# A change to a kernel

A Trainium2 kernel in Tile. Each change is traced through the code before it is run; then its result is given, and at the end why.

## The inputs

From the reference program:

~~~python
D_MODEL = 2048
BATCH = 1
SEQ = 512
DEPTH = 1
POOL_WINDOWS = (2, 4, 8, 16)
POOL_GROUPS = 4
POOL_GROUP_DIM = D_MODEL // 16
POOL_WIDTH = POOL_GROUPS * POOL_GROUP_DIM
GDN_HEAD_DIM = 128
GDN_HEADS = (3 * D_MODEL // 8) // GDN_HEAD_DIM
GDN_WIDTH = GDN_HEADS * GDN_HEAD_DIM
GDN_CONV = 4
GDN_CHUNK = 64
LRU_BLOCK_DIM = 128
LRU_WIDTH = D_MODEL - POOL_WIDTH - GDN_WIDTH
LRU_BLOCKS = LRU_WIDTH // LRU_BLOCK_DIM
LRU_CONV = 4
LRU_C = 8.0
IN_SIZES = (POOL_WIDTH, GDN_WIDTH, GDN_WIDTH, GDN_WIDTH, GDN_WIDTH, GDN_HEADS, GDN_HEADS, LRU_WIDTH, LRU_WIDTH)
IN_COLS = POOL_WIDTH + 4 * GDN_WIDTH + 2 * GDN_HEADS + 2 * LRU_WIDTH
D_FF = 3 * D_MODEL
FFN_CONV = 3
EPS = 1e-6
kernel_name = 'hymba_pool_gdn_rglru_convffn'
_drawn_inputs = setup_inputs
def setup_inputs(seed: int = 0) -> dict:
    key = jax.random.key(seed)
    ks = jax.random.split(key, 24)
    f32 = jnp.float32
    L = DEPTH
    nrm = lambda k, shape, sc: jax.random.normal(k, shape, f32) * sc
    gain = lambda k, shape: 1.0 + 0.02 * jax.random.normal(k, shape, f32)
    dt = jnp.exp(jax.random.uniform(ks[8], (L, GDN_HEADS), f32, np.log(1e-3), np.log(1e-1)))
    a0 = jax.random.uniform(ks[17], (L, LRU_WIDTH), f32, 0.9, 0.999) ** (1.0 / LRU_C)
    return {
        'x': nrm(ks[0], (BATCH, SEQ, D_MODEL), 1.0),
        'norm1_w': gain(ks[1], (L, D_MODEL)),
        'w_in': nrm(ks[2], (L, D_MODEL, IN_COLS), D_MODEL ** -0.5),
        'pool_w': nrm(ks[3], (L, POOL_GROUPS, POOL_GROUP_DIM, POOL_GROUP_DIM), POOL_GROUP_DIM ** -0.5),
        'pool_b': nrm(ks[4], (L, POOL_GROUPS, POOL_GROUP_DIM), 0.01),
        'pool_scale': 0.5 + 0.05 * jax.random.normal(ks[5], (L, POOL_WIDTH), f32),
        'gdn_conv_w': nrm(ks[6], (L, GDN_CONV, 3 * GDN_WIDTH), GDN_CONV ** -0.5),
        'gdn_a_log': jnp.log(jax.random.uniform(ks[7], (L, GDN_HEADS), f32, 1.0, 16.0)),
        'gdn_dt_bias': dt + jnp.log(-jnp.expm1(-dt)),
        'gdn_norm_w': gain(ks[9], (L, GDN_HEAD_DIM)),
        'lru_conv_w': nrm(ks[10], (L, LRU_CONV, LRU_WIDTH), LRU_CONV ** -0.5),
        'lru_conv_b': nrm(ks[11], (L, LRU_WIDTH), 0.01),
        'lru_wa': nrm(ks[12], (L, LRU_BLOCKS, LRU_BLOCK_DIM, LRU_BLOCK_DIM), LRU_BLOCK_DIM ** -0.5),
        'lru_ba': nrm(ks[13], (L, LRU_WIDTH), 0.01),
        'lru_wx': nrm(ks[14], (L, LRU_BLOCKS, LRU_BLOCK_DIM, LRU_BLOCK_DIM), LRU_BLOCK_DIM ** -0.5),
        'lru_bx': nrm(ks[15], (L, LRU_WIDTH), 0.01),
        'lru_lambda': jnp.log(a0 / (1.0 - a0)),
        'w_out': nrm(ks[16], (L, D_MODEL, D_MODEL), D_MODEL ** -0.5),
        'norm2_w': gain(ks[18], (L, D_MODEL)),
        'ffn_up': nrm(ks[19], (L, D_MODEL, 2 * D_FF), D_MODEL ** -0.5),
        'ffn_conv_w': nrm(ks[20], (L, FFN_CONV, D_FF), FFN_CONV ** -0.5),
        'ffn_down': nrm(ks[21], (L, D_FF, D_MODEL), D_FF ** -0.5),
        'final_norm_w': gain(ks[22], (D_MODEL,)),
    }
def setup_inputs(seed=0):
    import zlib
    import numpy as np
    out = dict(_drawn_inputs(seed))
    spreads = {}
    factors = {'norm1_w': 3.662,
     'pool_b': 64.0,
     'gdn_norm_w': 6.837,
     'lru_conv_b': 2.936,
     'lru_ba': 64.0,
     'lru_bx': 64.0,
     'norm2_w': 11.508,
     'final_norm_w': 7.944,
     'pool_scale': 6.437}
    for name, (base, spread) in spreads.items():
        noise = np.random.default_rng([zlib.crc32(name.encode()), seed]).standard_normal(out[name].shape)
        drawn = base * np.exp(spread * noise) if base else spread * noise
        out[name] = __import__('jax').numpy.asarray(drawn.astype(out[name].dtype))
    for name, factor in factors.items():
        out[name] = (out[name] * factor).astype(out[name].dtype)
    return out
~~~

## The kernel

This version passes the check below. Parts that the changes do not touch are left out, as marked.

~~~python
from contextlib import ExitStack
import numpy as np
import concourse.bass as bass
import concourse.tile as tile
from concourse import mybir
F32 = mybir.dt.float32
F32R = mybir.dt.float32r
BF16 = mybir.dt.bfloat16
I32 = mybir.dt.int32
AF = mybir.ActivationFunctionType
ALU = mybir.AluOpType
AX = mybir.AxisListType
PSUM = bass.MemoryType.PSUM
DRAM = bass.MemoryType.DRAM
P = 128
S = 512
D = 2048
KT = D // P
NC = S // P
H = 6
NB = 6
NG = 4
WINS = (2, 4, 8, 16)
NFF = 48
EPS = 1e-6
NT = 11
NW = 4
_W = [("gcw", 72), ("lcw", 24), ("lcb", 6), ("lba", 6), ("lbx", 6), ("lam", 6), ("pb", 4), ("psc", 4),
      ("gnw", 1), ("fcw", 144), ("n2", 16), ("nf", 16)]
COL = {}
_o = 0
for _n, _w in _W:
    COL[_n] = _o
    _o += _w
NPRM = _o
U0, Q0, K0, V0, Z0, A0, XR0, GR0 = 0, 512, 1280, 2048, 2816, 3584, 3596, 4364
COL0 = {"u": U0, "q": Q0, "k": K0, "v": V0, "z": Z0, "xr": XR0, "gr": GR0}
ORDER = []
for _p, _u, _v in ((0, "xr0 gr0", "xr1 gr1 xr2"), (2, "gr2 xr3", "gr3 xr4 gr4"), (4, "xr5 gr5", "")):
    _l = [[(w[:2], int(w[2])) for w in t.split()] for t in (_u, _v)]
    ORDER += [("k", _p), ("k", _p + 1), ("q", _p), ("q", _p + 1)] + _l[0] + [("v", _p), ("v", _p + 1)] + _l[1]
ORDER += [("u", _g) for _g in range(NG)] + [("z", _h) for _h in range(H)]
UNITS = [(_k, _i, COL0[_k] + P * _i) for _k, _i in ORDER]
# ... lines 44 to 51 stand in the diff
INV_WAIT = 22.0
DOWN_GAP = 1.2
ND = 4
NWARM = 14
Y1, Y2, Y3 = 2.2, 2.8, 2.2
MANUAL = {mybir.EngineType.PE, mybir.EngineType.SP}
def bc(ap, n):
    return ap.unsqueeze(2).broadcast_to([ap.shape[0], ap.shape[1], n])
class Body:
    def __init__(self, tc, io):
        self.tc, self.nc, self.io = tc, tc.nc, io
        self.now, self.cos, self.polling = 0.0, [], False
    def spawn(self, gen):
        self.cos.append([self.now, gen])
        self.poll()
    def poll(self):
        if self.polling:
            return
        self.polling = True
        for co in list(self.cos):
            if co[0] <= self.now and co in self.cos:
# ... lines 73 to 91 left out
    def rsqrt(self, out, a, tag, n, iters=3):
# ... lines 93 to 96 left out
        nc.vector.tensor_scalar(y.bitcast(I32), t.bitcast(I32), -1, 0x5F3759DF, op0=ALU.mult, op1=ALU.add)
        for i in range(iters):
            nc.vector.scalar_tensor_tensor(out=t, in0=y, scalar=-0.5, in1=y, op0=ALU.mult, op1=ALU.mult)
            nc.vector.tensor_tensor(out=t, in0=t, in1=a, op=ALU.mult)
            nc.vector.scalar_tensor_tensor(out=out if i == iters - 1 else y, in0=t, scalar=1.5, in1=y,
                                           op0=ALU.add, op1=ALU.mult)
    def softplus(self, pool, out, x, n, tag, sign=1.0):
# ... lines 104 to 111 left out
        nc.vector.tensor_scalar(s, u, 2.0, None, op0=ALU.add)
# ... lines 113 to 116 left out
        for k in (15, 13, 11, 9, 7, 5, 3, 1):
            nc.vector.tensor_tensor(out=u, in0=u, in1=z, op=ALU.mult)
            nc.vector.tensor_scalar(u, u, 1.0 / k, None, op0=ALU.add)
        nc.vector.tensor_tensor(out=u, in0=u, in1=s, op=ALU.mult)
        nc.vector.tensor_scalar(ab, x, sign, 0.0, op0=ALU.mult, op1=ALU.max)
        nc.vector.scalar_tensor_tensor(out=out, in0=u, scalar=2.0, in1=ab, op0=ALU.mult, op1=ALU.add)
    def token_rstd(self, ssum, pool, tag, out):
        nc = self.nc
        n = ssum.shape[1] // P
        pt = self.aux.tile([P, S], F32, tag="aux", name=f"ps_{tag}")
        for c in range(n):
            nc.tensor.matmul(pt[:, c:c + 1], ssum[:, c * P:(c + 1) * P], self.ones[:, 0:1], start=True, stop=True)
            self.now += 0.43
        ms = pool.tile([P, n], F32, tag=f"ms{n}", name=f"ms_{tag}")
        nc.vector.tensor_scalar(ms, pt[:, 0:n], 1.0 / D, EPS, op0=ALU.mult, op1=ALU.add)
# ... lines 132 to 134 left out
        ps = self.aux.tile([P, S], F32, tag="aux", name=f"{tag}_ps")
        for c in range(n):
            self.mm_s(ps[:, c * P:(c + 1) * P], rt[:, c:c + 1].broadcast_to([P, P]), self.ident)
        nc.scalar.copy(out=out, in_=ps[:, 0:n * P])
        self.rtok = rt
    def prep(self, src, name, pre="w"):
        nc = self.nc
        raw = self.wp.tile([P, 1024], F32, tag="raw", name=f"raw_{name}", bufs=3)
        nc.sync.dma_start(out=raw, in_=src)
        pool, n = (self.wp, NW) if pre == "w" else (self.wd, ND)
        hi = pool.tile([P, 1024], F32R, tag=pre + "hi", name=f"hi_{name}", bufs=n)
        lo = pool.tile([P, 1024], F32R, tag=pre + "lo", name=f"lo_{name}", bufs=n)
        nc.scalar.copy(out=hi, in_=raw)
        nc.vector.tensor_tensor(out=lo, in0=raw, in1=hi.bitcast(F32), op=ALU.subtract)
        return hi, lo
    def prep_half(self, src, i, name):
        return self.prep(src[:, 8 * i:8 * i + 8, :].rearrange("p k c -> p (k c)"), f"{name}_{i}")
    def prep_unit(self, src, name):
        return [self.prep_half(src, i, name) for i in range(2)]
    def mm3(self, ps, hi, lo, sl, a, b, start, stop):
        nc = self.nc
        nc.tensor.matmul(ps, hi[:, sl], a, start=start, stop=False)
        nc.tensor.matmul(ps, hi[:, sl], b, start=False, stop=False)
        nc.tensor.matmul(ps, lo[:, sl], a, start=False, stop=stop)
    def gemm(self, units, ah, al, before=None):
        for kt in range(KT):
            if before is not None:
                before(kt)
            sl = slice((kt % 8) * P, (kt % 8) * P + P)
            for ps, wts in units:
                hi, lo = wts[kt // 8]
                self.mm3(ps, hi, lo, sl, ah[kt], al[kt], kt == 0, kt == KT - 1)
                self.step(3 * T_R)
    def prm(self, name, i=0):
        return self.prmt[:, COL[name] + i:COL[name] + i + 1]
    def square_into(self, ssum, x, pool, d, tag, bufs, eng):
        nc = self.nc
        if d == 0:
            nc.scalar.activation(ssum, x, AF.Square)
            return
        sq = pool.tile([P, ssum.shape[1]], F32, tag=tag, name=f"sq{d}", bufs=bufs)
        nc.scalar.activation(sq, x, AF.Square)
        eng.tensor_tensor(out=ssum, in0=ssum, in1=sq, op=ALU.add)
    def split(self, x, n, name, scale=None):
        nc = self.nc
        h = self.ap_.tile([P, S], F32R, tag=f"ah{n}", name=f"{name}h{n}")
        l = self.ap_.tile([P, S], F32R, tag=f"al{n}", name=f"{name}l{n}")
        if scale is None:
            nc.scalar.copy(out=h, in_=x)
            nc.vector.tensor_tensor(out=l, in0=x, in1=h.bitcast(F32), op=ALU.subtract)
        else:
            nc.scalar.activation(h, x, AF.Copy, scale=scale)
            nc.vector.scalar_tensor_tensor(out=l, in0=x, scalar=scale, in1=h.bitcast(F32),
                                           op0=ALU.mult, op1=ALU.subtract)
        return h, l
    def run(self):
        tc, nc, io = self.tc, self.nc, self.io
        with ExitStack() as ctx:
            pool = lambda name, **k: ctx.enter_context(tc.tile_pool(name=name, **k))
            self.cp = cp = pool("const", bufs=1)
            self.sm = pool("small", bufs=1)
            self.wp = pool("wts", bufs=1)
            self.ap_ = pool("acts", bufs=1)
            self.mm = pool("mm", bufs=4, space=PSUM)
            self.aux = pool("aux", bufs=4, space=PSUM)
            self.dr = pool("scratch", bufs=1, space=DRAM)
            ctx.enter_context(tc.manual_schedule(engines=MANUAL))
# ... lines 202 to 207 left out
    def psum(self, name):
        return self.mm.tile([P, S], F32, tag="mm", name=name)
    def auxt(self, name):
        return self.aux.tile([P, NC, P], F32, tag="aux", name=name)
    def tmp(self, name, shape=None, dt=F32):
        return self.tp.tile(shape or [P, S], dt, tag="t", name=name, bufs=NT)
    def parts(self, x, hi, lo):
        self.nc.scalar.copy(out=hi, in_=x)
        self.nc.vector.tensor_tensor(out=lo, in0=x, in1=hi.bitcast(F32), op=ALU.subtract)
    def in_phase(self):
        tc, nc, io = self.tc, self.nc, self.io
        with ExitStack() as ctx:
            pool = lambda name, **k: ctx.enter_context(tc.tile_pool(name=name, **k))
# ... lines 221 to 228 left out
            ah, al = [], []
            wts = {0: [], 1: []}
            wab = self.tmp("wab", [P, KT, 12])
            wab2 = [self.gp.tile([P, 8, P], F32R, tag=("LT", "T")[i], name=f"wab2_{i}", bufs=1) for i in range(2)]
            ssum = self.tmp("ssum1")
# ... lines 234 to 237 left out
            n1 = g1.tile([P, KT], F32, name="n1")
# ... lines 239 to 243 left out
            def x_tile(kt):
                xr = self.tmp(f"xraw{kt}")
                if kt == 0:
                    nc.sync.dma_start(out=wab, in_=io["w_ab"])
                nc.sync.dma_start(out=xr, in_=io["xT"][:, kt, :])
                if kt == 0:
                    nc.sync.dma_start(out=n1, in_=io["n1"])
                    for i, t in enumerate(wab2):
                        nc.scalar.copy(out=t[:, :, 0:12], in_=wab[:, 8 * i:8 * i + 8, :])
                        nc.vector.tensor_tensor(out=t[:, :, 12:24], in0=wab[:, 8 * i:8 * i + 8, :],
                                                in1=t[:, :, 0:12].bitcast(F32), op=ALU.subtract)
                h, l = self.split(xr, kt, "x", n1[:, kt:kt + 1])
                ah.append(h)
                al.append(l)
                self.square_into(ssum, xr, self.tp, kt, "t", NT, nc.gpsimd)
            x_tile(0)
            wts[0].append(self.prep_half(io["w_in"][0], 0, "in0"))
            x_tile(1)
            wts[1].append(self.prep_half(io["w_in"][1], 0, "in1"))
            for kt in range(KT):
                if kt + 2 < KT:
                    x_tile(kt + 2)
                if kt == 4:
                    wts[0].append(self.prep_half(io["w_in"][0], 1, "in0"))
                    wts[1].append(self.prep_half(io["w_in"][1], 1, "in1"))
                if kt == 12:
                    nc.sync.dma_start(out=self.cst, in_=io["cst"])
                    nc.sync.dma_start(out=self.prmt, in_=io["prm"])
                for t, a in enumerate((ah, al)):
                    nc.tensor.matmul(psab, wab2[kt // 8][:, kt % 8, :], a[kt], start=kt == 0 and t == 0,
                                     stop=kt == KT - 1 and t == 1)
                sl = slice((kt % 8) * P, (kt % 8) * P + P)
                for u in range(2):
                    hi, lo = wts[u][kt // 8]
                    self.mm3(first[u], hi, lo, sl, ah[kt], al[kt], kt == 0, kt == KT - 1)
                self.step(8 * T_R)
            del wts[0], wts[1]
            wts[2] = self.prep_unit(io["w_in"][2], "in2")
            wts[3] = self.prep_unit(io["w_in"][3], "in3")
            self.rstd = g1.tile([P, S], F32, name="rstd1b")
            self.rcnt = g1.tile([P, NG, 16], F32, name="rcnt")
            nc.sync.dma_start(out=self.rcnt, in_=io["rcnt"])
            self.spawn(self.gdn_gates(ssum, psab))
# ... lines 287 to 320 left out
    def start(self, n, ps):
        kind, i, _ = UNITS[n]
# ... lines 323 to 350 left out
    def gdn_gates(self, ssum, psab):
        nc, g1, io = self.nc, self.g1, self.io
# ... lines 353 to 358 left out
        nc.scalar.copy(out=abT, in_=psab)
# ... lines 360 to 369 left out
        t3 = lambda nm: g1.tile([P, NC, H], F32, name=nm)
        f2 = lambda t: t.rearrange("p c h -> p (c h)")
        beta, g, x, ea = t3("beta"), t3("g"), t3("gx"), g1.tile([P, 1, H], F32, name="ea")
# ... lines 373 to 397 left out
    def gdn_front(self, kind, h, ps):
# ... lines 399 to 423 left out
        sq = self.tmp(f"sq_{kind}{h}", [P, NC, P])
# ... lines 425 to 437 left out
            at = gp.tile([P, NC, P], F32, tag="at", name=f"at{h}", bufs=2)
# ... lines 439 to 454 left out
        for c in range(NC):
            nc.vector.scalar_tensor_tensor(out=ft[:, c, :], in0=pg[:, c, :], scalar=self.G[:, c, h:h + 1],
                                           in1=self.mask, op0=ALU.subtract, op1=ALU.min)
# ... lines 458 to 464 left out
        nc.scalar.copy(out=kbT, in_=pk)
# ... lines 466 to 475 left out
    def gdn_pair(self, p):
# ... lines 477 to 490 left out
        for j in range(31):
# ... lines 492 to 495 left out
            nc.gpsimd.tensor_tensor(out=tl[:, j + 1:32, 0:j + 1], in0=tl[:, j + 1:32, 0:j + 1], in1=t,
                                    op=ALU.subtract)
# ... lines 498 to 511 left out
        for h in hs:
            s = slice((h % 2) * NC, (h % 2 + 1) * NC)
            self.spawn(self.tri_inverse(h, LT[:, s, :], T[:, s, :], TT[:, s, :]))
    def tri_inverse(self, h, LT, T, TT):
        nc = self.nc
        for lev in (32, 64):
            px = self.auxt(f"ps_x{h}_{lev}")
            for c in range(NC):
                self.mm_s(px[:, c, :], LT[:, c, :], T[:, c, :])
            X = self.tmp(f"X{h}_{lev}", [P, NC, P])
            nc.scalar.copy(out=X, in_=px)
            yield 5.0
            py = self.auxt(f"ps_yt{h}_{lev}")
# ... lines 525 to 536 left out
    def gdn_scan(self, h):
# ... lines 538 to 540 left out
        TT, at, kbT, bv, kd, qT = hd["TT"], hd["at"], hd["kbT"], hd["bv"], hd["kd"], hd["q"]
        o = self.tmp(f"o{h}", [P, NC, P])
        mo = gp.tile([P, NC], F32, tag="mo", name=f"mo{h}", bufs=2)
        sq = self.tmp(f"sqo{h}", [P, NC, P])
        st = None
        small = lambda tag, nm: self.tp.tile([P, P], F32, tag=tag, name=nm, bufs=3 if tag == "st" else 2)
        for c in range(NC):
            if c == 0:
                r = bv[:, 0, :]
            else:
                a = self.auxt(f"ps_s{h}_{c}")
                self.mm_s(a[:, 0, :], kbT[:, c, :], st)
                self.mm_s(a[:, 1, :], qT[:, c * P:(c + 1) * P], st)
                r = small("r", f"r{h}_{c}")
                nc.vector.scalar_tensor_tensor(out=r, in0=a[:, 0, :], scalar=self.neG[:, c, h:h + 1], in1=bv[:, c, :],
                                               op0=ALU.mult, op1=ALU.add)
                o1 = small("o1", f"o1{h}_{c}")
                nc.scalar.activation(o1, a[:, 1, :], AF.Copy, scale=self.eG[:, c, h:h + 1])
                yield Y1
            b = self.auxt(f"ps_v{h}_{c}")
            self.mm_s(b[:, 0, :], TT[:, c, :], r)
            vn = small("vn", f"vn{h}_{c}")
            nc.scalar.copy(out=vn, in_=b[:, 0, :])
            yield Y2
            if c < NC - 1:
                d = self.auxt(f"ps_d{h}_{c}")
                self.mm_s(d[:, 0, :], kd[:, c, :], vn)
                st2 = small("st", f"st{h}_{c}")
                if c == 0:
                    nc.vector.tensor_copy(st2, d[:, 0, :])
                else:
                    nc.vector.scalar_tensor_tensor(out=st2, in0=st, scalar=self.eGl[:, c, h:h + 1], in1=d[:, 0, :],
                                                   op0=ALU.mult, op1=ALU.add)
                st = st2
            po = self.auxt(f"ps_o{h}_{c}")
# ... lines 576 to 578 left out
            else:
                nc.vector.tensor_tensor(out=o[:, c, :], in0=po[:, 0, :], in1=o1, op=ALU.add)
            nc.scalar.activation(sq[:, c, :], o[:, c, :], AF.Square, accum_out=mo[:, c:c + 1])
# ... lines 582 to 586 left out
        nc.vector.tensor_scalar(mo, mo, EPS, None, op0=ALU.add)
# ... lines 588 to 596 left out
        nc.scalar.activation(yt, pt.rearrange("p c d -> p (c d)"), AF.Copy, scale=self.prm("gnw"))
# ... lines 598 to 614 left out
    def lru_front(self, b, ps):
        nc, io = self.nc, self.io
        wl = self.tmp(f"wl{b}", [P, 2, P])
        nc.sync.dma_start(out=wl, in_=io["w_lru"][:, :, b, :])
        x1 = self.evac(ps, f"xr{b}")
        xc = self.tmp(f"xc{b}")
        self.conv(x1, xc, "lcw", b, 4, bias=self.prm("lcb", b))
# ... lines 622 to 627 left out
        for gi, bn in enumerate(("lba", "lbx")):
            pg = self.aux.tile([P, S], F32, tag="aux", name=f"ps_l{b}_{gi}")
            self.mm3(pg, w2[:, 0, :], w2[:, 1, :], slice(gi * P, gi * P + P), xh, xl, True, True)
            self.now += 3 * T_R
            t = self.tmp(f"lg{b}_{gi}")
            nc.scalar.activation(t, pg, AF.Sigmoid, bias=self.prm(bn, b))
            gates.append(t)
# ... lines 635 to 637 left out
        nc.scalar.activation(a, r, AF.Exp, scale=self.sc[:, b:b + 1])
        nc.scalar.activation(r, r, AF.Tanh, scale=self.nsc[:, b:b + 1])
        a2 = self.tmp(f"la2{b}")
        nc.gpsimd.tensor_tensor(out=a2, in0=a, in1=a, op=ALU.mult)
        nc.vector.scalar_tensor_tensor(out=a2, in0=a2, scalar=1.0, in1=r, op0=ALU.add, op1=ALU.mult)
# ... lines 643 to 646 left out
        nc.vector.tensor_tensor_scan(out=hh, data0=a, data1=i, initial=0.0, op0=ALU.mult, op1=ALU.add)
# ... lines 648 to 658 left out
    def pool_mixer(self, g, ps):
# ... lines 660 to 662 left out
        nc.sync.dma_start(out=wp, in_=self.io["w_pool"][:, g, :])
        u = self.evac(ps, f"u{g}")
        s, k = u, 1
        while k < win:
            s2 = self.tmp(f"pl{g}_{k}")
            nc.scalar.copy(out=s2[:, :k], in_=s[:, :k])
            nc.vector.tensor_tensor(out=s2[:, k:], in0=s[:, k:], in1=s[:, :S - k], op=ALU.add)
            s, k = s2, 2 * k
        d = self.tmp(f"pd{g}")
        nc.vector.scalar_tensor_tensor(out=d, in0=s, scalar=1.0 / win, in1=u, op0=ALU.mult, op1=ALU.subtract)
        nc.vector.tensor_tensor(out=d[:, :win], in0=s[:, :win], in1=self.rcnt[:, g, :win], op=ALU.mult)
        nc.vector.tensor_tensor(out=d[:, :win], in0=d[:, :win], in1=u[:, :win], op=ALU.subtract)
        w2 = self.tmp(f"wp2_{g}", [P, 2, P], F32R)
        self.parts(wp, w2[:, 0, :], w2[:, 1, :])
        dh, dl = self.tmp(f"pdh{g}", dt=F32R), self.tmp(f"pdl{g}", dt=F32R)
        self.parts(d, dh, dl)
        yield 9.0
        pp = self.aux.tile([P, S], F32, tag="aux", name=f"ps_p{g}")
        self.mm3(pp, w2[:, 0, :], w2[:, 1, :], slice(0, P), dh, dl, True, True)
        self.now += 3 * T_R
        y = self.gp.tile([P, S], F32, tag=("kT", "ft")[g % 2], name=f"y_pool{g}", bufs=2)
        nc.vector.tensor_scalar(y, pp, self.prm("pb", g), self.prm("psc", g), op0=ALU.add, op1=ALU.mult)
        self.y[g] = y
    def out_phase(self):
        tc, nc, io = self.tc, self.nc, self.io
        with ExitStack() as ctx:
            pool = lambda name, **k: ctx.enter_context(tc.tile_pool(name=name, **k))
            g2 = pool("g2", bufs=1)
            ep = self.ep = pool("ffn", bufs=1)
            def acc_tiles(src, nm):
                acc, acc2 = [], []
                for d in range(0, KT, 2):
                    t = ep.tile([P, 2, S], F32, tag=f"acc{d}", name=f"{nm}{d}")
                    nc.sync.dma_start(out=t, in_=src(d))
# ... lines 697 to 766 stand in the diff
            def load_g(j):
                q = j // G % 2
                raw = ep.tile([P, S], F32, tag=f"ea{2 + j % 2}", name=f"graw{j}")
                nc.sync.dma_start(out=raw, in_=gd[j])
                t = ep.tile([P, 2, S], F32R, tag=("r1", f"ea{j % 2}")[q], name=f"gs{j}", bufs=(2, 1)[q])
                nc.scalar.copy(out=t[:, 0, :], in_=raw)
                nc.vector.tensor_tensor(out=t[:, 1, :], in0=raw, in1=t[:, 0, :].bitcast(F32), op=ALU.subtract)
                gh[j], gl[j] = t[:, 0, :], t[:, 1, :]
            def down_weights(j0, i):
                return [self.prep(io["w_down"][j][:, 1024 * i:1024 * i + 1024], f"d{j}_{i}")
                        for j in range(j0, j0 + G)]
            for j in range(G):
                load_g(j)
            wd = down_weights(0, 0)
            acc, acc2 = acc_tiles(lambda d: x1d[:, d:d + 2, :], "accd")
            for j0 in range(0, NFF - G, G):
                for d in range(KT):
                    if d == 0:
                        nxt = down_weights(j0, 1)
                        for j in range(j0 + G, j0 + 2 * G):
# ... lines 787 to 790 left out
                    ps = self.aux.tile([P, S], F32, tag="aux", name=f"ps_d{j0}_{d}")
                    wsl = slice((d % 8) * P, (d % 8) * P + P)
                    for i in range(G):
                        hi, lo = wd[i]
                        self.mm3(ps, hi, lo, wsl, gh[j0 + i], gl[j0 + i], i == 0, i == G - 1)
                    self.step(3 * G * T_R)
                    nc.vector.tensor_tensor(out=acc[d], in0=acc[d], in1=ps, op=ALU.add)
                wd = nxt
            j0 = NFF - G
            wl = [wd, down_weights(j0, 1)]
            HS = S // 2
            NP, ND_ = (2, 6), 10
            s3 = g2.tile([P, 2, HS], F32, tag="ssum", name="ssum3")
            r3 = g2.tile([P, 2, HS], F32, tag="rstd", name="rstd3")
            pts, norm_row = {}, {}
            AFTER = 9
            def sums(t, parts, last=False):
                first = t not in pts
                if first:
                    pts[t] = self.mm.tile([P, S], F32, tag="mm", name=f"ps_n3_{t}")
                for i, q in enumerate(parts):
                    for c in range(HS // P):
                        nc.tensor.matmul(pts[t][:, c:c + 1], q[:, c * P:(c + 1) * P], self.ones[:, 0:1],
                                         start=first and i == 0 and c == 0, stop=last and i == len(parts) - 1,
                                         skip_group_check=True)
                        self.now += 0.21
            def finish(t, late):
                sl = slice(t * HS, (t + 1) * HS)
                for d in range(ND_, KT):
                    nc.scalar.activation(acc[d][:, sl], acc[d][:, sl], AF.Copy, scale=self.prm("nf", d))
                yield 4.0 if t == 0 else 0.5
                n = HS // P
                sums(t, late[-2:] + [s3[:, t, :]], last=True)
                pt = pts[t]
                ms = g2.tile([P, n], F32, tag=f"ms{n}", name=f"ms3_{t}", bufs=2)
                nc.vector.tensor_scalar(ms, pt[:, 0:n], 1.0 / D, EPS, op0=ALU.mult, op1=ALU.add)
# ... lines 827 to 832 left out
                nc.scalar.copy(out=r3[:, t, :], in_=ps[:, 0:HS])
                norm_row[t] = ps
            def scale(t, e):
                sl = slice(t * HS, (t + 1) * HS)
                a = acc[e][:, sl]
                if e < ND_:
                    nc.vector.scalar_tensor_tensor(out=a, in0=a, scalar=self.prm("nf", e), in1=norm_row[t][:, 0:HS],
                                                   op0=ALU.mult, op1=ALU.mult)
                else:
                    nc.gpsimd.tensor_tensor(out=a, in0=a, in1=r3[:, t, :], op=ALU.mult)
                if e % 2:
                    nc.sync.dma_start(out=io["outT"][:, e - 1:e + 1, sl], in_=acc2[e // 2][:, :, sl])
            for t in range(2):
                sl = slice(t * HS, (t + 1) * HS)
                late, ps8, n8 = [], {}, 8 if t == 0 else 0
                def part(d, i):
                    hi, lo = wl[d // 8][i]
                    wsl = slice((d % 8) * P, (d % 8) * P + P)
                    self.mm3(ps8[d][:, :HS], hi, lo, wsl, gh[j0 + i][:, sl], gl[j0 + i][:, sl], i == 0, i == G - 1)
                    self.step(3 * T_R * HS / S)
                def parts(ds):
                    for d in ds:
                        pl, tag = (self.mm, "mm") if d % 2 else (self.aux, "aux")
                        ps8[d] = pl.tile([P, S], F32, tag=tag, name=f"ps_e{t}_{d}")
                        part(d, 0)
                    for d in ds:
                        for i in range(1, G):
                            part(d, i)
                        a = acc[d][:, sl]
                        nc.vector.tensor_tensor(out=a, in0=a, in1=ps8[d][:, :HS], op=ALU.add)
                        q = self.ap_.tile([P, HS], F32, tag=("ah", "al")[t] + str(d), name=f"sq3_{t}_{d}")
                        if d == 0:
                            nc.scalar.activation(s3[:, t, :], a, AF.Square)
                            continue
                        nc.scalar.activation(q, a, AF.Square)
                        if d < KT - NP[t]:
                            nc.gpsimd.tensor_tensor(out=s3[:, t, :], in0=s3[:, t, :], in1=q, op=ALU.add)
                        else:
                            late.append(q)
                            if len(late) > 2:
                                sums(t, late[-3:-2])
                        if t == 1 and d > AFTER:
                            self.ensure(lambda: 0 in norm_row)
                            scale(0, d - AFTER - 1)
                            if d - AFTER - 1 + ND_ < KT:
                                scale(0, d - AFTER - 1 + ND_)
                if n8:
                    parts(range(n8))
                for d in range(n8, KT):
                    parts([d])
                if t == 1:
                    for e in range(KT - AFTER - 1, ND_):
                        scale(0, e)
                self.spawn(finish(t, late))
            self.ensure(lambda: not self.cos)
# ... lines 888 to 904 stand in the diff
    def block(self, j, f):
        g, i = self.CHAIN[f][1]
        return self.b.io["w_up"][j, g][:, 8 * i:8 * i + 8, :].rearrange("p k c -> p (k c)")
    def load(self, n):
        while self.n_load < min(n, len(self.slots)):
            _, j, f = self.slots[self.n_load]
            self.n_load += 1
            if f in ("b22", "b11", "b21"):
                r = self.CHAIN[f][0]
                tag, bufs = self.TAG[r]
                pool = self.b.wp if tag == "raw" else self.ep
                t = pool.tile([P, 1024], F32, tag=tag, name=f"{r}{j}", bufs=bufs)
                self.nc.sync.dma_start(out=t, in_=self.block(j, f))
                self.raw[j, r] = t
    def split(self, n):
        nc, wp = self.nc, self.b.wp
        while self.n_split < min(n, len(self.slots)):
            _, j, f = self.slots[self.n_split]
            self.n_split += 1
            raw = self.raw[j, self.CHAIN[f][0]]
            hi = wp.tile([P, 1024], F32R, tag="whi", name=f"hi_{f}_{j}", bufs=NW)
            lo = wp.tile([P, 1024], F32R, tag="wlo", name=f"lo_{f}_{j}", bufs=NW)
            nc.scalar.copy(out=hi, in_=raw)
            nc.vector.tensor_tensor(out=lo, in0=raw, in1=hi.bitcast(F32), op=ALU.subtract)
# ... lines 929 to 937 stand in the diff
        first = (j, k) not in self.bank
        if first:
            pool, tag = (b.aux, "aux") if k == "z" else (b.mm, "mm")
            self.bank[j, k] = pool.tile([P, S], F32, tag=tag, name=f"ps_{k}{j}")
        ps = self.bank[j, k][:, 0:HT]
# ... lines 943 to 954 stand in the diff
        x, y, z = (self.bank.get((j, k)) for k in "xyz")
# ... lines 956 to 981 stand in the diff
            h = ep.tile([P, 2, S], F32, tag=f"acc{8 + 2 * (j % 2)}", name=f"h{j}")
            def conv():
                tt(out=h[:, 0, :], in0=gv[:, 0, :], in1=self.rstd, op=ALU.mult)
                b.conv(h[:, 0, :], h[:, 1, :], "fcw", j, 3)
            def gelu():
                nc.scalar.activation(h[:, 1, :], h[:, 1, :], AF.Gelu_apprx_tanh)
            def mul():
                tt(out=gv[:, 1, :], in0=gv[:, 1, :], in1=h[:, 1, :], op=ALU.mult)
                self.gd[j] = b.dr.tile([P, S], F32, name=f"g{j}")
            at(1, conv)
            at(2, gelu)
            at(3, mul)
            at(4, lambda: nc.sync.dma_start(out=self.gd[j], in_=gv[:, 1, :]))
            del self.st[j]
    def run(self):
        n = len(self.slots)
        for self.now in range(n + 5):
            self.load(self.now + self.LEAD + 1)
            self.split(self.now + self.LAG + 1)
            for fn in self.todo.pop(self.now, []):
                fn()
            if self.now < n:
                _, j, f = self.slots[self.now]
# ... lines 1005 to 1007 left out
def _layout(inputs):
    c = np.ascontiguousarray
    a = {k: np.asarray(v) for k, v in inputs.items()}
# ... lines 1011 to 1014 left out
    r["xT"] = c(x.reshape(S, KT, P).transpose(2, 1, 0))
    w = a["w_in"][0].reshape(KT, P, -1)
    r["w_in"] = c(np.stack([w[:, :, c0:c0 + P].transpose(1, 0, 2) for _, _, c0 in UNITS]))
    r["w_ab"] = c(w[:, :, A0:A0 + 12].transpose(1, 0, 2))
    wo = a["w_out"][0].reshape(KT, P, KT, P)[np.array(KORDER)]
    r["w_out"] = c(wo.transpose(2, 1, 0, 3))
    r["w_up"] = c(a["ffn_up"][0].reshape(KT, P, 2, NFF, P).transpose(3, 2, 1, 0, 4))
    r["w_down"] = c(a["ffn_down"][0].reshape(NFF, P, D))
    r["w_lru"] = c(np.stack([a["lru_wa"][0], a["lru_wx"][0]]).transpose(2, 0, 1, 3))
    r["w_pool"] = c(a["pool_w"][0].transpose(1, 0, 2))
    taps = lambda v: v.reshape(v.shape[0], -1, P).transpose(2, 1, 0).reshape(P, -1)
    cols = {"gcw": taps(a["gdn_conv_w"][0]), "lcw": taps(a["lru_conv_w"][0]), "lcb": ch(a["lru_conv_b"][0]),
            "lba": ch(a["lru_ba"][0]), "lbx": ch(a["lru_bx"][0]), "lam": ch(a["lru_lambda"][0]),
            "pb": ch(a["pool_b"][0]), "psc": ch(a["pool_scale"][0]), "gnw": ch(a["gdn_norm_w"][0]),
            "fcw": taps(a["ffn_conv_w"][0]), "n2": ch(a["norm2_w"][0]),
            "nf": ch(a["final_norm_w"])}
    r["n1"] = c(ch(a["norm1_w"][0]))
    r["prm"] = c(np.concatenate([cols[n] for n, _ in _W], axis=1))
    r["hb"] = c(np.stack([a["gdn_a_log"][0], a["gdn_dt_bias"][0]])[None])
    i = np.arange(P)
    up = i[None, :] >= i[:, None]
    r["cst"] = c(np.stack([np.eye(P), up, np.where(up, 0.0, -1e30), np.ones((P, P))]).astype(np.float32)
# ... lines 1037 to 1043 left out
def kernel(**inputs):
# ... lines 1045 to 1047 left out
    arrays, io = {}, {}
    for name, v in _layout(inputs).items():
        arrays[f"in_{name}"] = v
        io[name] = nc.dram_tensor(f"in_{name}", v.shape, mybir.dt.from_np(v.dtype), kind="ExternalInput").ap()
    io["outT"] = nc.dram_tensor("outT", (P, KT, S), F32, kind="ExternalOutput").ap()
    with tile.TileContext(nc, schedule_with_timeline_sim=True) as tc:
        Body(tc, io).run()
# ... lines 1055 to 1057 left out
~~~

## The check

Each version is built for the chip and then run in the instruction-level simulator with its race detector on. The run must end, and the outputs must be finite and agree with the reference within bounds. A version can fail by a data race, a semaphore race, a deadlock, NaN or inf, wrong values, a read of memory that it has not written, or a refusal by the build. The simulator fills memory that was never written with NaN and refuses most reads of bytes that still belong to an earlier tile. Tile gives a tile its slot at its first write; tiles of one tag take their slots in the order in which the code first writes them, while other ready work may be reordered; a deadlock over slots is found when the kernel is built.

## Change 1, to the kernel above

~~~diff
--- before.py
+++ after.py
@@ -44,8 +44,7 @@
 NU = len(UNITS)
 KORDER = [0, 1, 2, 3] + [10 + i for i in range(6)] + [4 + i for i in range(6)]
 HT, HK = S // 2, KT // 2
-FORMS = ["a11", "s3", "s1", "s4", "a12", "s2", "a22"]
-EARLY, LATE = FORMS[:3], FORMS[3:]
+BLOCKS, SUMS = ["a11", "a12", "a22"], ["s3", "s1", "s2", "s4"]
 DORD = [d + 8 * i for d in range(8) for i in range(2)]
 G = 2
 T_R, T_S, T_T = 0.216, 0.218, 0.109
@@ -697,70 +696,130 @@
                     acc2.append(t)
                     acc += [t[:, 0, :], t[:, 1, :]]
                 return acc, acc2
-            acc, acc2 = acc_tiles(lambda d: io["xT"][:, d:d + 2, :], "acc")
+            xp = []
+            for p in range(HK):
+                t = ep.tile([P, 2, S], F32, tag=f"acc{2 * p}", name=f"xp{p}")
+                nc.sync.dma_start(out=t, in_=io["xT"].rearrange("q (i k) s -> q k i s", i=2)[:, p])
+                xp.append(t)
+            acc = lambda d: xp[d % HK][:, d // HK, :]
             x1d = self.dr.tile([P, KT, S], F32, name="x1d")
             ssum = g2.tile([P, S], F32, tag="ssum", name="ssum2")
             rstd = g2.tile([P, S], F32, tag="rstd", name="rstd2")
-            self.forms = {f: [None] * HK for f in FORMS}
-            early = {}
-            def form_tile(f, p):
-                if f in EARLY:
-                    if (f, p // 2) not in early:
-                        early[f, p // 2] = ep.tile([P, 2, 2, HT], F32R, tag=f"ea{EARLY.index(f) * 4 + p // 2}",
-                                                   name=f"fm_{f}_{p // 2}")
-                    return early[f, p // 2][:, p % 2]
-                n = LATE.index(f)
-                return self.ap_.tile([P, 2, HT], F32R, tag=("ah", "al")[n % 2] + str(2 * p + n // 2), name=f"fm_{f}_{p}")
-            def pair_forms(p):
-                xs = ep.tile([P, 2, S], F32, tag="r3", name=f"xs{p}")
+            self.forms = {f: [None] * HK for f in BLOCKS + SUMS}
+            free = [f"{t}{n}" for n in range(KT) for t in ("ah", "al")]
+            tt = nc.vector.tensor_tensor
+            st = {}
+            def act_tile(name, shape):
+                return self.ap_.tile(shape, F32R, tag=free.pop(0), name=name)
+            def sums(p):
+                big = p == HK - 1
+                xs = ep.tile([P, 2, S], F32, tag="acc12" if big else "r3", name=f"xs{p}")
                 for i in range(2):
-                    nc.scalar.activation(xs[:, i, :], acc[p + 8 * i], AF.Copy, scale=self.prm("n2", p + 8 * i))
-                st = ep.tile([P, 4, HT], F32, tag="r1", name=f"st{p}", bufs=2)
+                    nc.scalar.activation(xs[:, i, :], acc(p + 8 * i), AF.Copy, scale=self.prm("n2", p + 8 * i))
+                t = st[p] = ep.tile([P, 4, HT], F32, tag="acc8" if big else "r1", name=f"st{p}", bufs=1 if big else 2)
                 a11, a21, a12, a22 = xs[:, 0, 0:HT], xs[:, 0, HT:S], xs[:, 1, 0:HT], xs[:, 1, HT:S]
-                tt = nc.vector.tensor_tensor
-                tt(out=st[:, 0, :], in0=a11, in1=a21, op=ALU.subtract)
-                tt(out=st[:, 1, :], in0=a21, in1=a22, op=ALU.subtract)
-                tt(out=st[:, 2, :], in0=st[:, 1, :], in1=a11, op=ALU.subtract)
-                tt(out=st[:, 3, :], in0=st[:, 2, :], in1=a12, op=ALU.add)
-                src = {"a11": a11, "s3": st[:, 0, :], "s1": st[:, 1, :], "s2": st[:, 2, :], "s4": st[:, 3, :],
-                       "a12": a12, "a22": a22}
-                for f in FORMS:
-                    t = form_tile(f, p)
-                    nc.scalar.copy(out=t[:, 0, :], in_=src[f])
-                    tt(out=t[:, 1, :], in0=src[f], in1=t[:, 0, :].bitcast(F32), op=ALU.subtract)
-                    self.forms[f][p] = t
+                tt(out=t[:, 1, :], in0=a21, in1=a22, op=ALU.subtract)
+                tt(out=t[:, 2, :], in0=t[:, 1, :], in1=a11, op=ALU.subtract)
+                tt(out=t[:, 3, :], in0=t[:, 2, :], in1=a12, op=ALU.add)
+                tt(out=t[:, 0, :], in0=a11, in1=a21, op=ALU.subtract)
+            def split_sums(p):
+                t = st.pop(p)
+                if p < HK - 2:
+                    fh, fl = (ep.tile([P, 4, HT], F32R, tag=f"ea{2 * p + i}", name=f"fs{i}_{p}") for i in range(2))
+                    nc.scalar.copy(out=fh, in_=t)
+                    tt(out=fl, in0=t, in1=fh.bitcast(F32), op=ALU.subtract)
+                    for i, f in enumerate(SUMS):
+                        self.forms[f][p] = fh[:, i, :], fl[:, i, :]
+                    return
+                for n in range(2):
+                    fh, fl = (act_tile(f"fs{i}_{p}_{n}", [P, 2, HT]) for i in range(2))
+                    nc.scalar.copy(out=fh, in_=t[:, 2 * n:2 * n + 2, :])
+                    tt(out=fl, in0=t[:, 2 * n:2 * n + 2, :], in1=fh.bitcast(F32), op=ALU.subtract)
+                    for i in range(2):
+                        self.forms[SUMS[2 * n + i]][p] = fh[:, i, :], fl[:, i, :]
+            def split_block(x, h, l, d):
+                nc.scalar.activation(h, x, AF.Copy, scale=self.prm("n2", d))
+                nc.vector.scalar_tensor_tensor(out=l, in0=x, scalar=self.prm("n2", d), in1=h.bitcast(F32),
+                                               op0=ALU.mult, op1=ALU.subtract)
+            def first_block(p):
+                t = act_tile(f"fa_{p}", [P, 2, HT])
+                split_block(acc(p)[:, 0:HT], t[:, 0, :], t[:, 1, :], p)
+                self.forms["a11"][p] = t[:, 0, :], t[:, 1, :]
+            def second_blocks(p):
+                h, l = (act_tile(f"fb{i}_{p}", [P, S]) for i in range(2))
+                split_block(acc(p + 8), h, l, p + 8)
+                self.forms["a12"][p] = h[:, 0:HT], l[:, 0:HT]
+                self.forms["a22"][p] = h[:, HT:S], l[:, HT:S]
             def out_done(d, ps):
-                nc.vector.tensor_tensor(out=acc[d], in0=acc[d], in1=ps, op=ALU.add)
+                tt(out=acc(d), in0=acc(d), in1=ps, op=ALU.add)
+                nc.gpsimd.dma_start(out=x1d[:, d, :], in_=acc(d))
+            def squares(d, eng, tag="r1", bufs=2):
                 if d == 0:
-                    nc.scalar.activation(ssum, acc[d], AF.Square)
-                else:
-                    sq = ep.tile([P, S], F32, tag="r1", name=f"sq{d}", bufs=2)
-                    nc.scalar.activation(sq, acc[d], AF.Square)
-                    nc.gpsimd.tensor_tensor(out=ssum, in0=ssum, in1=sq, op=ALU.add)
-                nc.gpsimd.dma_start(out=x1d[:, d, :], in_=acc[d])
-                if d >= 8:
-                    pair_forms(d - 8)
+                    nc.scalar.activation(ssum, acc(d), AF.Square)
+                    return
+                sq = ep.tile([P, S], F32, tag=tag, name=f"sq{d}", bufs=bufs)
+                nc.scalar.activation(sq, acc(d), AF.Square)
+                eng.tensor_tensor(out=ssum, in0=ssum, in1=sq, op=ALU.add)
+            def finished(n, ps):
+                d = DORD[n]
+                out_done(d, ps)
+                squares(d, nc.gpsimd)
+                if d >= HK:
+                    sums(d - HK)
+                    if d - HK < HK - 2:
+                        split_sums(d - HK)
             def norm2():
                 yield 5.0
                 yield from self.token_rstd(ssum, g2, "n2", rstd)
             for n in range(2):
-                out_done(DORD[n], self.first_out[n])
+                finished(n, self.first_out[n])
             wts = self.out_w
+            wts += [[], []] * 7
+            half = lambda n, i: wts[n].append(self.prep_half(io["w_out"][DORD[n]], i, f"o{n}"))
             for n in range(2, KT - 2):
                 ps = self.psum(f"ps_o{n}")
                 self.gemm([(ps, wts[n])], self.ah, self.al)
-                if n + 2 < KT:
-                    wts.append(self.prep_unit(io["w_out"][DORD[n + 2]], f"o{n + 2}"))
-                out_done(DORD[n], ps)
+                if n + 2 < KT - 2:
+                    half(n + 2, 0)
+                    half(n + 2, 1)
+                elif n + 2 == KT - 2:
+                    half(KT - 2, 0)
+                    half(KT - 1, 0)
+                else:
+                    half(KT - 2, 1)
+                    half(KT - 1, 1)
+                if n < KT - 3:
+                    finished(n, ps)
+            up = UpProjection(self, ep, rstd)
+            ctx.enter_context(tc.manual_schedule(engines={mybir.EngineType.DVE, mybir.EngineType.Activation,
+                                                          mybir.EngineType.Pool}))
+            def during(kt):
+                if kt == 0:
+                    finished(KT - 3, ps)
+                elif kt == 2:
+                    split_sums(HK - 2)
+                elif kt == 3:
+                    up.load(up.LEAD)
+                p = {4: 0, 5: 1, 7: 2, 8: 3, 10: 4, 11: 5, 13: 6}.get(kt)
+                if p is not None:
+                    first_block(p)
+                    second_blocks(p)
+                if kt in (9, 12):
+                    up.split(1 if kt == 9 else 2)
             last = [self.psum(f"ps_o{n}") for n in (KT - 2, KT - 1)]
-            self.gemm([(last[i], wts[KT - 2 + i]) for i in range(2)], self.ah, self.al)
-            up = UpProjection(self, ep, rstd)
-            up.prologue()
+            self.gemm([(last[i], wts[KT - 2 + i]) for i in range(2)], self.ah, self.al, before=during)
             for i in range(2):
                 out_done(DORD[KT - 2 + i], last[i])
-            ctx.enter_context(tc.manual_schedule(engines={mybir.EngineType.DVE, mybir.EngineType.Activation,
-                                                          mybir.EngineType.Pool}))
-            self.spawn(norm2())
+            first_block(HK - 1)
+            up.split(3)
+            sums(HK - 1)
+            split_sums(HK - 1)
+            second_blocks(HK - 1)
+            def last_squares():
+                for i in range(2):
+                    squares(DORD[KT - 2 + i], nc.vector, ("acc10", "acc14")[i], 1)
+                self.spawn(norm2())
+            up.todo[1] = [last_squares]
             gd = up.run()
             self.ensure(lambda: not self.cos)
             gh, gl = {}, {}
@@ -888,17 +947,18 @@
             for e in (0, 1, 10, 2, 3, 11, 4, 5, 12, 6, 7, 13, 8, 9, 14, 15):
                 scale(1, e)
 class UpProjection:
-    SLOT = {"b22": 0, "b11": 2, "t3": 4, "t1": 6, "t2": 8, "b21": 10, "t4": 12}
+    SLOT = {"b11": 0, "t1": 3, "b22": 4, "b21": 5, "t2": 6, "t3": 8, "t4": 9}
     ACT_FORM = {"b22": "s4", "b11": "a11", "t3": "s3", "t1": "s1", "t2": "s2", "b21": "a12", "t4": "a22"}
-    CHAIN = {"b11": ("ra", (0, 0)), "t1": ("ra", (1, 0)), "b22": ("rb", (1, 1)), "t3": ("rb", (1, 0)),
-             "t2": ("rb", (0, 0)), "t4": ("rb", (0, 1)), "b21": ("rc", (0, 1))}
-    NEXT = {"b11": "t1", "b22": "t3", "t3": "t2", "t2": "t4"}
-    TAG = {"ra": ("r1", 2), "rb": ("raw", 3), "rc": ("r3", 1)}
-    BANK = {"b22": "z", "t1": "z", "b11": "x", "b21": "x", "t3": "y", "t2": "y", "t4": "y"}
+    CHAIN = {"b11": ("ra", (0, 0)), "t1": ("ra", (1, 0)), "t2": ("ra", (1, 1)), "t4": ("ra", (0, 1)),
+             "b22": ("rb", (1, 1)), "t3": ("rb", (1, 0)), "b21": ("rc", (0, 1))}
+    NEXT = {"b11": "t1", "t1": "t2", "t2": "t4", "b22": "t3"}
+    TAG = {"ra": ("raw", 3), "rb": ("r1", 2), "rc": ("r3", 1)}
+    BANK = {"b22": "z", "t1": "z", "b11": "x", "b21": "x", "t2": "y", "t3": "y", "t4": "y"}
     LAG, LEAD = 3, 7
     def __init__(self, body, ep, rstd):
         self.b, self.nc, self.ep, self.rstd = body, body.nc, ep, rstd
-        self.slots = sorted(((7 * j + o, j, f) for j in range(NFF) for f, o in self.SLOT.items()))
+        self.slots = sorted(((1 if (j, f) == (1, "b11") else 7 * j + o, j, f)
+                             for j in range(NFF) for f, o in self.SLOT.items()))
         self.raw, self.parts, self.bank, self.st = {}, {}, {}, {}
         self.todo, self.gd = {}, {}
         self.n_load = self.n_split = 0
@@ -929,9 +989,6 @@
             self.parts[j, f] = hi, lo
             if f in self.NEXT:
                 nc.gpsimd.dma_start(out=raw, in_=self.block(j, self.NEXT[f]), accum_op=ALU.add)
-    def prologue(self):
-        self.load(self.LEAD)
-        self.split(self.LAG)
     def product(self, j, f):
         nc, b = self.nc, self.b
         k = self.BANK[f]
@@ -943,12 +1000,12 @@
         hi, lo = self.parts.pop((j, f))
         for kt in range(HK):
             sl = slice(kt * P, kt * P + P)
-            t = b.forms[self.ACT_FORM[f]][kt]
+            ta, tb = b.forms[self.ACT_FORM[f]][kt]
             st, en = first and kt == 0, kt == HK - 1
             mm = lambda w, x, s, e: nc.tensor.matmul(ps, w[:, sl], x, start=s, stop=e, skip_group_check=True)
-            mm(hi, t[:, 0, :], st, False)
-            mm(hi, t[:, 1, :], False, False)
-            mm(lo, t[:, 0, :], False, en)
+            mm(hi, ta, st, False)
+            mm(hi, tb, False, False)
+            mm(lo, ta, False, en)
         b.step(8 * 0.36)
     def stage(self, j, f):
         nc, ep, b = self.nc, self.ep, self.b
@@ -956,26 +1013,25 @@
         ps = lambda t: t[:, 0:HT]
         tt = nc.vector.tensor_tensor
         at = lambda d, fn: self.todo.setdefault(self.now + d, []).append(fn)
-        if f == "b22":
+        if f == "b11":
             e = ep.tile([P, 4, HT], F32, tag=f"acc{2 * (j % 2)}", name=f"e{j}")
-            self.st[j] = {"z3": e[:, 0, :], "p1": e[:, 1, :], "y7": e[:, 2, :], "u3": e[:, 3, :]}
-            nc.scalar.copy(out=e[:, 0, :], in_=ps(z))
+            self.st[j] = {"p1": e[:, 0, :], "z1": e[:, 1, :], "v": e[:, 2, :], "u3": e[:, 3, :]}
+            nc.scalar.copy(out=e[:, 0, :], in_=ps(x))
             return
         s = self.st[j]
-        if f == "b11":
-            nc.scalar.copy(out=s["p1"], in_=ps(x))
+        if f == "t1":
+            nc.scalar.copy(out=s["z1"], in_=ps(z))
+        elif f == "b21":
+            s["gv"] = ep.tile([P, 2, S], F32, tag=f"acc{4 + 2 * (j % 2)}", name=f"gv{j}")
+            nc.scalar.copy(out=s["gv"][:, 0, 0:HT], in_=ps(x))
+        elif f == "t2":
+            tt(out=s["v"], in0=s["p1"], in1=ps(y), op=ALU.add)
+            tt(out=s["gv"][:, 1, 0:HT], in0=ps(z), in1=s["v"], op=ALU.subtract)
         elif f == "t3":
-            nc.scalar.copy(out=s["y7"], in_=ps(y))
-        elif f == "t2":
-            gv = s["gv"] = ep.tile([P, 2, S], F32, tag=f"acc{4 + 2 * (j % 2)}", name=f"gv{j}")
+            gv = s["gv"]
             tt(out=s["u3"], in0=s["p1"], in1=ps(y), op=ALU.add)
-            tt(out=s["z3"], in0=s["z3"], in1=s["u3"], op=ALU.add)
-            tt(out=s["y7"], in0=s["u3"], in1=s["y7"], op=ALU.subtract)
-            tt(out=gv[:, 1, HT:S], in0=ps(z), in1=s["z3"], op=ALU.subtract)
-            tt(out=gv[:, 1, 0:HT], in0=ps(z), in1=s["y7"], op=ALU.subtract)
+            tt(out=gv[:, 1, HT:S], in0=s["z1"], in1=s["u3"], op=ALU.subtract)
             at(1, lambda: tt(out=gv[:, 1, :], in0=gv[:, 1, :], in1=self.rstd, op=ALU.mult))
-        elif f == "b21":
-            nc.scalar.copy(out=s["gv"][:, 0, 0:HT], in_=ps(x))
         elif f == "t4":
             gv = s["gv"]
             tt(out=gv[:, 0, HT:S], in0=s["p1"], in1=ps(y), op=ALU.add)
~~~

### Trace

1. The diff, hunk by hunk.
- Constants: `FORMS`/`EARLY`/`LATE` become `BLOCKS` and `SUMS`.
- `out_phase`, input: eight `xp{p}` tiles on tags `acc0`..`acc14`, each holding rows p and p+8. `acc` becomes a function.
- `out_phase`, forms: `sums`, `split_sums`, `first_block` and `second_blocks` use tags `r1`, `r3`, `ea*`, `acc8`, `acc12` and the `ah*`/`al*` list `free`.
- `out_phase`, squares: `squares(d, eng, tag, bufs)`.
- `out_phase`, weights: `wts += [[], []] * 7` and `half`, on tags `raw`, `whi`, `wlo`.
- `out_phase`, tail: `during(kt)` inside the last gemm, the manual schedule moved earlier, and `last_squares` put in `up.todo[1]`.
- `UpProjection`: new slot order, chains and tags; `prologue` removed.
- `product` takes a pair of forms; `stage` has new algebra over `p1`, `z1`, `v`, `u3`, `gv`.

2. Input layout. `rearrange("q (i k) s -> q k i s", i=2)[:, p]` selects rows p and 8+p as [P, 2, S]. `acc(d)` is `xp[d % HK][:, d // HK, :]`, so `acc(7)` is `xp7[:, 0]` and `acc(15)` is `xp7[:, 1]`. The partition stays in dim 0. The values match.

3. Is the new product order still correct algebra? The chains give t1 = B11+B12, t2 = B11+B12+B22, t3 = B22+B12 and t4 = all four, the same sums as before. At t2, z holds s1·t1 + s4·b22 and v = p1 + s2·t2. The B11 terms cancel, B12 keeps a11 and B22 keeps a12, which is the up half for the first tokens. At t3, z1 − u3 leaves a21·B12 + a22·B22. At t4, p1 + y leaves a21·B11 + a22·B21. Every identity holds.

4. Slot positions. Sorted, they run b11_0, b11_1, t1_0, b22_0, b21_0, t2_0, t3_0, t4_0, t1_1, and so on. The offsets mod 7 are 0, 3, 4, 5, 6, 1, 2, all distinct. Bank y starts at t2, z at t1 and x at b11. `z1` is copied before b22 adds into z. Live mm banks around position 5 are x_0, x_1 and y_0, within four. The last t4 sits at position 335, its DMA at 339, and the loop runs to 340. `e0` on `acc0` ends at position 7 and `e2` starts at 12. This closes.

5. `rstd`: first read at now = 7, by the `at(1)` of t3_0. `norm2` is spawned at now = 1, leaving six products of 2.88 between. The old code spawned before position 0 and read at 6, also six products. The yields inside `token_rstd` are among the lines left out, but the distance has not shrunk.

6. `free` hands out ah0, al0, ah1, al1, and so on. Are any handed out before the last gemm has read them? `split_sums(6)` at kt = 2 takes four, covering kt 0 and 1. At kt = 4 three more reach ah3; at kt = 5 ten tiles reach al4; at 7 thirteen reach ah6; at 8 sixteen reach al7; at 10 nineteen reach ah9; at 11 twenty-two reach al10; at 13 twenty-five reach ah12. The remaining seven follow the gemm. The total is 4 + 24 + 4 = 32, the list's length. With the activations tagged by their kt, each tile goes out only after its matmuls stand in PE order.

7. `whi`/`wlo`, four slots. The halves 14_0, 15_0, 14_1, 15_1 are live in the last gemm by intent. `up.split(1)` at kt = 9 and `split(2)` at kt = 12 follow the end of the first halves at kt = 7. The tag counts are sound if each list holds its own halves.

8. Do they? `[[], []] * 7` repeats references to two list objects. The loop starts at `wts[2]`, and the old code appended index n+2 from n = 2, so `out_w` arrives with four entries. Indices 4, 6, 8, ... 14 are then one list A, and 5, 7, ... 15 another, B. `half(4, 0)` and `half(4, 1)` make A = [o4_0, o4_1]. `half(6, ..)` appends at A[2] and A[3]. `gemm` takes `wts[kt // 8]`, so unit 6 reads A[0] and A[1], the weights of unit 4. Units 8 to 14 do the same, and the odd ones reuse unit 5. This gives wrong output columns if the run gets that far, and it holds o4's slots until the last gemm.

9. Scratch on reused tags. `xs7` goes on `acc12`, held by xp6. xp6's readers are `finished(12)`, `finished(13)` at kt = 0, the blocks at kt = 13, and the x1d DMAs, all written earlier in the code. `st7` on `acc8` needs xp4 gone, and xp4's last blocks come at kt = 10. Neither new tile is computed from the tile it replaces: `sums(7)` reads xp7, on `acc14`. Both close.

10. `last_squares` runs `squares(DORD[KT - 2 + i], nc.vector, ("acc10", "acc14")[i], 1)`. DORD[14] = 7 and DORD[15] = 15. For i = 0, sq7 goes on `acc10`, where xp5 sat; it reads `acc(7)` in xp7, a different tag, and xp5 has been finished with since the blocks at kt = 11.

11. For i = 1, does sq15 collide with its own source? The tile comes from `ep.tile([P, S], F32, tag="acc14", ..., bufs=1)`. Its first write is `nc.scalar.activation(sq, acc(15), AF.Square)`. `acc(15)` is `xp[7][:, 1, :]`, and xp7 was made with `tag=f"acc{2 * p}"` at p = 7, which is `acc14`, in a pool with `bufs=1`. The tag has one slot. sq15 takes a slot at this write, so xp7 must first be released. That release depends on all of xp7's accessors, and this activation is one of them. The activation waits for a slot that only its own completion can free.

12. Can another order escape it? No second slot exists, and no schedule can move the write of sq15 away from its read of xp7, since both are one instruction. Activation is also under manual schedule there, so later copies queue behind it. The later add on DVE and `norm2`, which needs `ssum`, come behind it too.

13. Remaining operands: `split_block` is ACT plus DVE on SBUF. `stage` reads at most one PSUM tensor per VectorE instruction (`ps(y)` with `p1`, `ps(z)` with `v`), as the Trainium skill's PSUM page requires. GpSimd sees only SBUF, and its accumulating DMAs are on the queue that allows them.

14. Weighing. Two faults stand: the shared lists of step 8, which give finite wrong values at run time, and the one-slot cycle on `acc14` of step 11. The cycle is certain on every schedule and surfaces when the kernel is built, before any value is computed. The forecast is a deadlock over slots at sq15.

Verdict before the run: it deadlocks (chance of passing: 3 in 100).

### Result

The version deadlocked.

~~~text
DeadlockException: Deadlock detected!
Tile sq15_6465 (needed by I-6466, InstActivation from kernel.py::761) is waiting for a slot of tag 'acc14' of pool 'ffn' (bufs=1); all of that tag's slots are held by xp7_5334.
Tile rb2_6746 (needed by I-6747, InstDMACopy from kernel.py::977) is waiting for a slot of tag 'r1' of pool 'ffn' (bufs=2); all of that tag's slots are held by rb0_6253, rb1_6495.
If the tiles on a line above must be live at the same time, raise bufs= for their tag or give some of them another tag.
  line 1109, in kernel: with tile.TileContext(nc, schedule_with_timeline_sim=True) as tc:
~~~

## Why change 1 failed

Another version passed the same check. Against the failing version:

~~~diff
--- before.py
+++ after.py
@@ -774,7 +774,7 @@
             for n in range(2):
                 finished(n, self.first_out[n])
             wts = self.out_w
-            wts += [[], []] * 7
+            wts += [[] for _ in range(KT - len(wts))]
             half = lambda n, i: wts[n].append(self.prep_half(io["w_out"][DORD[n]], i, f"o{n}"))
             for n in range(2, KT - 2):
                 ps = self.psum(f"ps_o{n}")
@@ -817,7 +817,7 @@
             second_blocks(HK - 1)
             def last_squares():
                 for i in range(2):
-                    squares(DORD[KT - 2 + i], nc.vector, ("acc10", "acc14")[i], 1)
+                    squares(DORD[KT - 2 + i], nc.vector, ("acc10", "acc6")[i], 1)
                 self.spawn(norm2())
             up.todo[1] = [last_squares]
             gd = up.run()
~~~

The pool `ffn` gives tag `acc14` one slot, and `xp7` takes it (`tag=f"acc{2 * p}"` at p = 7). In `last_squares`, i = 1 calls `squares(DORD[15], nc.vector, "acc14", 1)`. DORD[15] is 15, so `nc.scalar.activation(sq, acc(d), AF.Square)` reads `xp[7][:, 1, :]` while its output `sq15` asks for `acc14`. The slot is freed only after every accessor of `xp7` has finished, and this activation is one of them, so it waits on itself. The message names exactly this pair: `sq15_6465` waits, and `xp7_5334` holds all slots of `acc14`.

The second line, `rb2_6746` waiting on `r1`, is likely a consequence. ScalarE is under manual order, so the later splits that read `rb0` and `rb1` stand behind the blocked square.

The deciding rule comes from the code, the stated slot rule and the message: a tile takes its slot at its first write, so an instruction cannot read the holder of the one-slot tag it newly allocates. The repair's `("acc10", "acc6")[i]` puts `sq15` where `xp3` sat. The last readers of `xp3`, its blocks at kt = 8, are written before it. That cures the cycle.

On a chip. The build stops while the instructions are being ordered, so no program exists and nothing reaches a chip.

The trace in hindsight. The forecast was right. Step 11 decided it by resolving `acc(15)` to `xp7` and setting its tag beside that of `sq15`; step 12 rightly saw that no order helps. Recounted: the 32 tiles from `free`, the 336 products with the last at position 335, the six products before `rstd`, and the Strassen-type identities.

Step 8's shared lists are a real second fault by the printed code. The build stopped first, so the wrong values are not run. The passing version lacks it: `[[] for _ in range(KT - len(wts))]` makes separate lists. The length of `out_w` was inferred from the old append order, and the yields in step 5 are left out. The failing result settles neither.

To carry over. When a change places a temporary on a reused one-slot tag, resolve the instruction's inputs through their indices to their own tags, and check that none of them is the tile now holding that slot.
